# A change to a kernel

A Trainium2 kernel in Tile. Each change is traced through the code before it is run; then its result is given, and at the end why.

## The inputs

From the reference program:

~~~python
D_MODEL = 1024
BATCH = 1
SEQ = 256
DEPTH = 2
PLE_DIM = 256
N_HEADS = 16
HEAD_DIM = 64
ATT_DIM = N_HEADS * HEAD_DIM
NSA_KV_HEADS = 4
NSA_KV_DIM = NSA_KV_HEADS * HEAD_DIM
CMP_BLOCK = 32
CMP_STRIDE = 16
CMP_HIDDEN = 256
SEL_BLOCK = 64
SEL_TOPN = 16
WINDOW = 512
NSA_Q_BLOCK = 64
NSA_PROJ = ATT_DIM + 6 * NSA_KV_DIM + 3 * N_HEADS
MOBA_KV_HEADS = 4
MOBA_KV_DIM = MOBA_KV_HEADS * HEAD_DIM
MOBA_BLOCK = 256
MOBA_TOPK = 3
MOBA_Q_BLOCK = 16
N_GROUPS = 4
EXPERTS_PER_GROUP = 8
N_EXPERTS = N_GROUPS * EXPERTS_PER_GROUP
TOPK_IN_GROUP = 2
D_EXPERT = 128
NORM_EPS = 1e-6
FORCED_SCORE = 1e9
kernel_name = 'hybrid_nsa_moba_yoco_hmoe'
_drawn_inputs = setup_inputs
def setup_inputs(seed: int = 0) -> dict:
    key = jax.random.key(seed)
    keys = iter(jax.random.split(key, 40))
    def nrm(shape, scale):
        return jax.random.normal(next(keys), shape, jnp.float32) * scale
    def gain(shape):
        return 1.0 + 0.05 * jax.random.normal(next(keys), shape, jnp.float32)
    n_a = (DEPTH + 1) // 2
    n_b = DEPTH - n_a
    cmp_in = CMP_BLOCK * HEAD_DIM
    return {
        'x': nrm((BATCH, SEQ, D_MODEL), 1.0),
        'p': nrm((DEPTH, BATCH, SEQ, PLE_DIM), 1.0),
        'ln_mix': gain((DEPTH, D_MODEL)),
        'ln_ffn': gain((DEPTH, D_MODEL)),
        'ln_ple': gain((DEPTH, D_MODEL)),
        'a_w_in': nrm((n_a, D_MODEL, NSA_PROJ), D_MODEL ** -0.5),
        'a_q_norm': gain((n_a, HEAD_DIM)),
        'a_k_norm': gain((n_a, 3, HEAD_DIM)),
        'a_ck_pos': nrm((n_a, CMP_BLOCK, HEAD_DIM), 0.1),
        'a_ck_w1': nrm((n_a, cmp_in, CMP_HIDDEN), cmp_in ** -0.5),
        'a_ck_w2': nrm((n_a, CMP_HIDDEN, HEAD_DIM), CMP_HIDDEN ** -0.5),
        'a_cv_pos': nrm((n_a, CMP_BLOCK, HEAD_DIM), 0.1),
        'a_cv_w1': nrm((n_a, cmp_in, CMP_HIDDEN), cmp_in ** -0.5),
        'a_cv_w2': nrm((n_a, CMP_HIDDEN, HEAD_DIM), CMP_HIDDEN ** -0.5),
        'a_w_out': nrm((n_a, ATT_DIM, D_MODEL), ATT_DIM ** -0.5),
        'kv_norm': gain((D_MODEL,)),
        'w_kv_shared': nrm((D_MODEL, 2 * MOBA_KV_DIM), D_MODEL ** -0.5),
        'k_norm_shared': gain((HEAD_DIM,)),
        'b_w_q': nrm((n_b, D_MODEL, ATT_DIM), D_MODEL ** -0.5),
        'b_q_norm': gain((n_b, HEAD_DIM)),
        'b_w_out': nrm((n_b, ATT_DIM, D_MODEL), ATT_DIM ** -0.5),
        'moe_w_group': nrm((DEPTH, D_MODEL, N_GROUPS), D_MODEL ** -0.5),
        'moe_b_group': nrm((DEPTH, N_GROUPS), 0.01),
        'moe_w_expert': nrm((DEPTH, D_MODEL, N_EXPERTS), D_MODEL ** -0.5),
        'moe_b_expert': nrm((DEPTH, N_EXPERTS), 0.01),
        'moe_w_gate': nrm((DEPTH, N_EXPERTS, D_MODEL, D_EXPERT), D_MODEL ** -0.5),
        'moe_w_up': nrm((DEPTH, N_EXPERTS, D_MODEL, D_EXPERT), D_MODEL ** -0.5),
        'moe_w_down': nrm((DEPTH, N_EXPERTS, D_EXPERT, D_MODEL), D_EXPERT ** -0.5),
        'ple_w_proj': nrm((DEPTH, PLE_DIM, D_MODEL), PLE_DIM ** -0.5),
        'ple_w_gate': nrm((DEPTH, D_MODEL, D_MODEL), D_MODEL ** -0.5),
    }
def setup_inputs(seed=0):
    import zlib
    import numpy as np
    out = dict(_drawn_inputs(seed))
    spreads = {}
    factors = {'ln_ple': 2.695,
     'a_ck_pos': 4.077,
     'k_norm_shared': 3.149,
     'b_q_norm': 2.904,
     'moe_b_expert': 3.093}
    for name, (base, spread) in spreads.items():
        noise = np.random.default_rng([zlib.crc32(name.encode()), seed]).standard_normal(out[name].shape)
        drawn = base * np.exp(spread * noise) if base else spread * noise
        out[name] = jnp.asarray(drawn.astype(out[name].dtype))
    for name, factor in factors.items():
        out[name] = (out[name] * factor).astype(out[name].dtype)
    return out
~~~

## The kernel

This version passes the check below. Parts that the changes do not touch are left out, as marked.

~~~python
from contextlib import ExitStack
from functools import partial
import concourse.bass as bass
import concourse.tile as tile
from concourse import mybir
from concourse.masks import make_identity
from concourse._compat import with_exitstack
F32 = mybir.dt.float32
F32R = mybir.dt.float32r
BF16 = mybir.dt.bfloat16
I32 = mybir.dt.int32
U32 = mybir.dt.uint32
AF = mybir.ActivationFunctionType
ALU = mybir.AluOpType
AX = mybir.AxisListType
P = 128
S = 256
D = 1024
NT = S // P
NK = D // P
H = 16
HD = 64
NE = 32
NG = 4
CAP = 32
EXP_LN = "natural_log_exp_and_others"
SIGMOID = "sigmoid_and_others"
NCMP = 15
EPS = 1e-6
BIG = 1e30
RING_KB = 103
SKIP = 1 << 20
SLOPE = [2.0 ** (-8.0 * (i + 1) / H) for i in range(H)]
@with_exitstack
def hybrid_kernel(ctx: ExitStack, tc: tile.TileContext, I: dict, out: bass.AP, dbg=None):
    nc = tc.nc
    dbg = dbg or {}
    cp = ctx.enter_context(tc.tile_pool(name="const", bufs=1))
    big = ctx.enter_context(tc.tile_pool(name="big", bufs=1))
    wk = ctx.enter_context(tc.tile_pool(name="work", bufs=2))
    sm = ctx.enter_context(tc.tile_pool(name="small", bufs=2))
    ring = ctx.enter_context(tc.tile_pool(name="wring", bufs=1)).ring(RING_KB * 1024)
    ps = ctx.enter_context(tc.tile_pool(name="psum", bufs=4, space=bass.MemoryType.PSUM))
    uid = [0]
    def nm(s):
        uid[0] += 1
        return f"{s}_{uid[0]}"
    def pa(shape, dt=F32):
        return ps.tile(shape, dt, tag="pa", name=nm("pa"))
    def pb(shape, dt=F32):
        return ps.tile(shape, dt, tag="pb", name=nm("pb"))
    def bt(tag, shape, dt=F32):
        return big.tile(shape, dt, tag=tag, name=nm(tag))
    def wt(tag, shape, dt=F32, bufs=None):
        return wk.tile(shape, dt, tag=tag, name=nm(tag), bufs=bufs)
    def st(tag, shape, dt=F32, bufs=None):
        return sm.tile(shape, dt, tag=tag, name=nm(tag), bufs=bufs)
    flip = [0]
    def copy_any(o, i):
        flip[0] ^= 1
        if flip[0]:
            nc.vector.tensor_copy(o, i)
        else:
            nc.scalar.copy(o, i)
    def act_tables(name, ins):
        with tc.issue_after(ins.ins):
            nc.scalar.preload_act_table_set(name)
    def dump(name, ap):
        if name in dbg:
            nc.sync.dma_start(dbg[name], ap)
    def load(shape, parts, name):
        t = ring.tile(shape, F32, name=nm(name))
        for o, src in parts(t):
            nc.sync.dma_start(o, src)
        return t
    def wrows(w, c0, c1):
        return w[:, c0:c1].rearrange("(p k) n -> p k n", k=NK)
    def load_cols(w, c0, c1, name, parts=1):
        kk = NK // parts
        return load([P, NK, c1 - c0],
                    lambda t: [(t[:, i * kk:(i + 1) * kk], wrows(w, c0, c1)[:, i * kk:(i + 1) * kk])
                               for i in range(parts)], name)
    nc.scalar.preload_act_table_set(EXP_LN)
    h = cp.tile([P, NT, D], F32, name="h")
# ... lines 85 to 87 left out
    class Weights:
        def __init__(self, w, c0, c1, g, paired=False):
            self.n, self.g, self.paired, self.t = c1 - c0, g, paired, {}
            self.raw = [load([P, 2, self.n], lambda t, k=k: [(t, wrows(w, c0, c1)[:, k:k + 2])], "raw")
                        for k in range(0, NK, 2)]
        def prep(self, k1):
            for k in range(len(self.t), min(k1, NK)):
                w = ring.tile([P, 2, self.n], F32R, name=nm("wsp"))
                src, hi, lo, g = self.raw[k // 2][:, k % 2, :], w[:, 0], w[:, 1], self.g[:, k:k + 1]
                if self.paired:
                    nc.scalar.activation(pairs(hi), src.rearrange("p (b i d) -> p i b d", b=2, d=HD), AF.Copy, scale=g)
                    for b in range(2):
                        o = pairs(lo)[:, :, b, :]
                        nc.vector.scalar_tensor_tensor(o, src[:, b * 256:(b + 1) * 256].rearrange("p (i d) -> p i d", d=HD),
                                                       g, pairs(hi)[:, :, b, :].bitcast(F32), ALU.mult, ALU.subtract)
                else:
                    nc.scalar.activation(hi, src, AF.Copy, scale=g)
                    nc.vector.scalar_tensor_tensor(lo, src, g, hi.bitcast(F32), ALU.mult, ALU.subtract)
                self.t[k] = w
    def pairs(x):
        return x.rearrange("p (i b d) -> p i b d", b=2, d=HD)
    g_mix = cp.tile([P, 2, NK], F32, name="g_mix")
    B_c = Weights(w_in, 1024, 1536, g_mix[:, 0, :])
    nc.scalar.dma_start(g_mix, I["ln_mix"].rearrange("l (p k) -> p l k", k=NK))
    prow = cp.tile([32, P], F32, name="prow")
    for j, n in enumerate("kv"):
        nc.scalar.dma_start(prow[16 * j:16 * j + 16, :], I[f"a_c{n}_pos"][0].rearrange("(l two) d -> l (two d)", two=2))
    hrow = cp.tile([6, 2, HD], F32, name="hrow")
    for r0, src in ((0, I["a_k_norm"][0]), (3, I["a_q_norm"]), (4, I["b_q_norm"]), (5, I["k_norm_shared"][None, :])):
        n = src.shape[0]
        nc.scalar.dma_start(hrow[r0:r0 + n], src[:, None, :].to_broadcast([n, 2, HD]))
    ident = cp.tile([P, P], F32, name="ident")
    make_identity(nc, ident)
    eps_c = cp.tile([P, 1], F32, name="eps_c")
    nc.vector.memset(eps_c, EPS)
    blk1 = cp.tile([P, P], F32, name="blk1")
# ... lines 124 to 127 left out
    for n in "kv":
        t2 = cp.tile([P, 2, HD], F32, name=f"w2{n}")
        nc.gpsimd.dma_start(t2, I[f"a_c{n}_w2"][0].rearrange("(c p) n -> p c n", p=P))
        w2.append(t2)
    islp = cp.tile([P, 8], F32, name="islp")
    slp = cp.tile([P, 16], F32, name="slp")
# ... lines 134 to 138 left out
    d_q0 = cp.tile([P, P], F32, name="d_q0")
    d_q1 = cp.tile([P, S], F32, name="d_q1")
# ... lines 141 to 146 left out
    d_c = cp.tile([P, NT, 16], F32, name="d_c")
# ... lines 148 to 153 left out
    bsel = cp.tile([P, 4], F32, name="bsel")
# ... lines 155 to 159 left out
    bm = cp.tile([P, 2], F32, name="bm")
    nc.vector.tensor_reduce(bm[:, 0:1], bsel, AX.X, ALU.add)
    nc.vector.tensor_scalar(bm[:, 1:2], bm[:, 0:1], -1.0, 1.0, ALU.mult, ALU.add)
    hg = cp.tile([P, 6], F32, name="hg")
    pt = pb([P, 6])
    nc.tensor.transpose(pt, hrow.rearrange("r a b -> r (a b)"), ident[0:6, 0:6])
    nc.vector.tensor_copy(hg, pt)
    pos = cp.tile([P, 32], F32, name="pos")
    pt = pb([P, 32])
    nc.tensor.transpose(pt, prow, ident[0:32, 0:32])
    nc.vector.tensor_copy(pos, pt)
    qg = []
    for l in range(2):
        q_ = cp.tile([P, 8], F32, name=f"qg{l}")
        nc.vector.tensor_scalar(q_, islp, hg[:, 3 + l:4 + l], None, ALU.mult)
        qg.append(q_)
    g_ffn = cp.tile([P, 2, NK], F32, name="g_ffn")
    g_ple = cp.tile([P, 2, NK], F32, name="g_ple")
    g_kv = cp.tile([P, NK], F32, name="g_kv")
    wr = cp.tile([P, 2, NK, NE + NG], F32, name="wr")
    rb = cp.tile([P, 2, NE + NG], F32, name="rb")
    def late_constants():
        nc.gpsimd.dma_start(g_ffn, I["ln_ffn"].rearrange("l (p k) -> p l k", k=NK))
        for l in range(2):
            nc.gpsimd.dma_start(wr[:, l, :, 0:NE], I["moe_w_expert"][l].rearrange("(p k) e -> p k e", k=NK))
            nc.gpsimd.dma_start(wr[:, l, :, NE:NE + NG], I["moe_w_group"][l].rearrange("(p k) e -> p k e", k=NK))
        nc.gpsimd.dma_start(rb[:, :, 0:NE], I["moe_b_expert"].partition_broadcast(P))
        nc.gpsimd.dma_start(rb[:, :, NE:NE + NG], I["moe_b_group"].partition_broadcast(P))
        nc.gpsimd.dma_start(g_ple, I["ln_ple"].rearrange("l (p k) -> p l k", k=NK))
        nc.gpsimd.dma_start(g_kv, I["kv_norm"].rearrange("(p k) -> p k", k=NK))
    iota_e = cp.tile([P, NE], F32, name="iota_e")
    iota_s = cp.tile([P, CAP], F32, name="iota_s")
    iota_t = cp.tile([P, S], F32, name="iota_t")
    tok = cp.tile([P, NT], F32, name="tok")
    before = cp.tile([P, P], BF16, name="before")
    ones = cp.tile([P, P], BF16, name="ones")
    smask = cp.tile([P, 2, 4], F32, name="smask")
    row0 = cp.tile([P, 2], F32, name="row0")
    def moe_constants():
        nc.gpsimd.iota(row0, pattern=[[NE * P, 2]], base=SKIP, channel_multiplier=1,
                       allow_small_or_imprecise_dtypes=True)
        nc.gpsimd.iota(iota_e, pattern=[[1, NE]], base=0, channel_multiplier=0, allow_small_or_imprecise_dtypes=True)
        nc.gpsimd.iota(iota_s, pattern=[[1, CAP]], base=1, channel_multiplier=0, allow_small_or_imprecise_dtypes=True)
        nc.gpsimd.iota(iota_t, pattern=[[1, S]], base=1, channel_multiplier=0, allow_small_or_imprecise_dtypes=True)
        nc.gpsimd.iota(tok, pattern=[[P, NT]], base=1, channel_multiplier=1, allow_small_or_imprecise_dtypes=True)
        nc.gpsimd.memset(before, 1.0)
        nc.gpsimd.affine_select(before, before, pattern=[[1, P]], compare_op=ALU.is_gt, fill=0.0,
                                base=0, channel_multiplier=-1)
        nc.gpsimd.memset(ones, 1.0)
        nc.gpsimd.memset(smask, 1.0)
        nc.gpsimd.affine_select(smask, smask, pattern=[[0, 2], [-32, 4]], compare_op=ALU.is_ge, fill=0.0,
                                base=0, channel_multiplier=1)
        nc.gpsimd.affine_select(smask, smask, pattern=[[0, 2], [32, 4]], compare_op=ALU.is_ge, fill=0.0,
                                base=31, channel_multiplier=-1)
        nc.gpsimd.tensor_tensor(wr, wr, g_ffn[:, :, :, None].to_broadcast([P, 2, NK, NE + NG]), ALU.mult)
    last_act = []
    def columns(t):
        return h[:, t, :].rearrange("q (p k) -> q k p", k=NK)
    def inv_rms(t, ss, rstd):
        junk = wt("sq", [P, D], BF16)
        nc.scalar.activation(junk, h[:, t, :], AF.Square, accum_out=ss[:, t:t + 1])
        nc.scalar.activation(rstd[:, t:t + 1], ss[:, t:t + 1], AF.Ln, scale=1.0 / D, bias=eps_c)
        last_act.append(nc.scalar.activation(rstd[:, t:t + 1], rstd[:, t:t + 1], AF.Exp, scale=-0.5))
    def norm_T(pp=None, lo="XB"):
        pp = pp or pb
        xh = bt("XA", [P, NK, S], F32R)
        xl = bt(lo, [P, NK, S], F32R)
        ss = st("ss", [P, NT])
        rstd = st("rstd", [P, NT])
        for t in range(NT):
            ts_ = slice(t * P, (t + 1) * P)
            inv_rms(t, ss, rstd)
            dg = st("dg", [P, P])
            nc.vector.tensor_scalar(dg, ident, rstd[:, t:t + 1], None, ALU.mult)
            for k0 in range(0, NK, 4):
                pt = pp([P, 4, P])
                for k in range(4):
                    nc.tensor.matmul(pt[:, k, :], columns(t)[:, k0 + k, :], dg, start=True, stop=True)
                split(xh[:, k0:k0 + 4, ts_], xl[:, k0:k0 + 4, ts_], pt)
        return xh, xl
    def head_norm(src, gains):
        n = src.shape[1]
        sq = wt("sq", [P, n, S])
        nc.scalar.activation(sq, src, AF.Square)
        pss = pb([P, n, S])
        nc.tensor.matmul(pss, blk1, sq, start=True, stop=True)
        rs = wt("rs", [P, n, S])
        nc.scalar.activation(rs, pss, AF.Ln, scale=1.0 / HD, bias=eps_c)
        nc.scalar.activation(rs, rs, AF.Exp, scale=-0.5)
        for j in range(n):
            nc.vector.scalar_tensor_tensor(rs[:, j, :], src[:, j, :], gains[j], rs[:, j, :], ALU.mult, ALU.mult)
        return rs
    HALF = [slice(b * HD, (b + 1) * HD) for b in range(2)]
    def stack_q(v, qs):
        for b in range(2):
            hi = qs[HALF[b], :, b, :]
            nc.scalar.copy(hi, v[HALF[b]])
            nc.vector.tensor_tensor(qs[HALF[1 - b], :, b, :], v[HALF[b]], hi.bitcast(F32), ALU.subtract)
    def stack_k(v, k1, k2):
        for b in range(2):
            hi = k1[HALF[b], :, b, :]
            nc.scalar.copy(hi, v[HALF[b]])
            nc.vector.tensor_tensor(k2[HALF[b]], v[HALF[b]], hi.bitcast(F32), ALU.subtract)
            nc.scalar.copy(k1[HALF[1 - b], :, b, :], v[HALF[b]])
    def split(hi, lo, src):
        nc.scalar.copy(hi, src)
        nc.vector.tensor_tensor(lo, src, hi.bitcast(F32), ALU.subtract)
    def chain(w, use):
        for k in range(NK):
            w.prep(k + 3)
            wt_ = w.t.pop(k)
            w.t[k] = None
            use(k, wt_[:, 0], wt_[:, 1])
    def mm3(o, a, b, first, last):
        nc.tensor.matmul(o, a[0], b[0], start=first, stop=False)
        nc.tensor.matmul(o, a[0], b[1], start=False, stop=False)
        nc.tensor.matmul(o, a[1], b[0], start=False, stop=last)
    def feature_major(pts, k, w, x):
        for j, pt in enumerate(pts):
            for c in range(2):
                cs = slice((2 * j + c) * P, (2 * j + c + 1) * P)
                mm3(pt[:, c, :], [v[:, cs] for v in w], [v[:, k, :] for v in x], k == 0 and c == 0, k == NK - 1 and c == 1)
    def token_major(pts, k, w, x):
        for t, pt in enumerate(pts):
            mm3(pt, [v[:, k, t * P:(t + 1) * P] for v in x], w, k == 0, k == NK - 1)
    def proj_q(w, a, x, tag, g, nxt=None, use=None):
        pts = [pa([P, 2, S]) for _ in range(2)]
        chain(w, lambda k, *hl: feature_major(pts, k, hl, x))
        if nxt:
            nxt.prep(4)
        qs = bt(tag, [P, 4, 2, S], F32R)
        for j in range(2):
            c = 4 * a + 2 * j
            v = head_norm(pts[j], [g[:, c:c + 1], g[:, c + 1:c + 2]])
            stack_q(v, qs[:, 2 * j:2 * j + 2])
            if use:
                use(a, j, v)
        return qs
    def scores(c, nbr, qs, k1, k2, gates=None):
        a, i = divmod(c, 4)
        raw = []
        for b in range(2):
            q, sl = qs[a][:, i, b, :], HALF[b]
            s1 = pb([P, nbr, S])
            nc.tensor.matmul(s1, q[:, P:S], k1[:, a, b], start=True, stop=False)
            nc.tensor.matmul(s1, q[sl, P:S], k2[sl, a], start=False, stop=True)
            s0 = pb([P, nbr, P])
            nc.tensor.matmul(s0, q[:, 0:P], k1[:, a, b, :, 0:P], start=True, stop=False)
            nc.tensor.matmul(s0, q[sl, 0:P], k2[sl, a, :, 0:P], start=False, stop=True)
            raw.append((s0, s1))
        ws = []
        for b in range(2):
            hh = 8 * a + 4 * b + i
            s0, s1 = raw[b]
            p1 = wt("p1", [P, nbr, S], bufs=4)
            p0 = wt("p0", [P, nbr, P], bufs=4)
            mx = st("mx", [P, NT, nbr], bufs=4)
            sums = st("sums", [P, NT, nbr], bufs=4)
            for t, (pt_, st_, dt_) in enumerate(((p0, s0, d_q0), (p1, s1, d_q1))):
                for br in range(nbr):
                    nc.vector.tensor_tensor_reduce(pt_[:, br, :], st_[:, br, :], dt_, -SLOPE[hh], 3e38,
                                                   ALU.add, ALU.min, accum_out=mx[:, t, br:br + 1])
                    nc.scalar.activation(pt_[:, br, :], pt_[:, br, :], AF.Exp, bias=mx[:, t, br:br + 1],
                                         scale=-1.0, accum_out=sums[:, t, br:br + 1])
            cf = st("cf", [P, NT, nbr], bufs=4)
            nc.vector.reciprocal(cf, sums)
            if gates is not None:
                nc.vector.tensor_tensor(cf, cf, gates[:, :, 3 * hh + 1:3 * hh + 3], ALU.mult)
            for t, pt_ in enumerate((p0, p1)):
                for br in range(nbr):
                    nc.vector.tensor_scalar(pt_[:, br, :], pt_[:, br, :], cf[:, t, br:br + 1], None, ALU.mult)
            ws.append((p0, p1))
        return ws
    def values(c, nbr, ws, V, oT, cmp=None):
        a, i = divmod(c, 4)
        pts = []
        for b in range(2):
            p0, p1 = ws[b]
            ta = pa([P, nbr, S])
            tb = pa([P, nbr, P])
            for br in range(nbr):
                nc.tensor.transpose(ta[:, br, 0:P], p0[:, br, :], ident)
                nc.tensor.transpose(ta[:, br, P:S], p1[:, br, 0:P], ident)
                nc.tensor.transpose(tb[:, br, :], p1[:, br, P:S], ident)
            pta = wt("pta", [P, nbr, S])
            ptb = wt("ptb", [P, nbr, P])
            copy_any(pta, ta)
            copy_any(ptb, tb)
            pts.append((pta, ptb))
        po = pa([P, S])
        if cmp is not None:
            pcT, vblk = cmp
            rw = slice(32 * i, 32 * i + 32)
            nc.tensor.matmul(po, vblk[rw, a, :], pcT[rw, a, :], start=True, stop=False)
        def pv(b, kb, br, r0, r1, start, stop):
            g = 2 * a + b
            src = pts[b][0][:, br, r0:r1] if kb == 0 else pts[b][1][:, br, :]
            nc.tensor.matmul(po[b * HD:(b + 1) * HD, r0:r1], V[:, kb, br, g * HD:(g + 1) * HD], src,
                             start=start, stop=stop)
        if cmp is not None:
            for br in range(nbr):
                for b in range(2):
                    pv(b, 1, br, P, S, False, False)
            for br in range(nbr):
                for b in range(2):
                    pv(b, 0, br, 0, S, False, br == nbr - 1)
        else:
            for b in range(2):
                pv(b, 0, 0, 0, P, True, True)
            for b in range(2):
                pv(b, 0, 0, P, S, True, False)
            for b in range(2):
                pv(b, 1, 0, P, S, False, True)
        split(oT[a][:, 0, i, :], oT[a][:, 1, i, :], po)
    def attend(fill, nbr, qs, k1, k2, V, oT, gates=None, cmp=None):
        ws = scores(0, nbr, qs, k1, k2, gates)
        for c in range(8):
            fill(c)
            nxt = scores(c + 1, nbr, qs, k1, k2, gates) if c < 7 else None
            values(c, nbr, ws, V, oT, cmp)
            ws = nxt
    def load_wout(w, a, name):
        return load([P, 4, D], lambda t: [
            (t[b * HD:(b + 1) * HD], w[a * 512 + b * 256:a * 512 + (b + 1) * 256, :]
             .rearrange("(i j) n -> j i n", j=HD)) for b in range(2)], name)
    def out_w(wo, n, i):
        w = ring.tile([P, 2, 512], F32R, name=nm("wsp"))
        split(w[:, 0], w[:, 1], wo[:, i, n * 512:(n + 1) * 512])
        return w
    def out_proj(oT, ws, t, n):
        pt = pa([P, 512])
        for i in range(4):
            mm3(pt, [oT[:, x, i, t * P:(t + 1) * P] for x in range(2)], [ws[i][:, x] for x in range(2)], i == 0, i == 3)
        hs = h[:, t, n * 512:(n + 1) * 512]
        nc.vector.tensor_tensor(hs, hs, pt, ALU.add)
    gm0 = g_mix[:, 0, :]
    B_s = [Weights(w_in, 1536, 2048, gm0)]
    xs = norm_T()
    B_c.prep(4)
    xc = bt("X5", [P, 2, 4, 272])
    blk = bt("X2", [P, 2, 16, 4, 16])
    nc.gpsimd.memset(xc[:, :, :, 256:272], 0.0)
    pts = [pa([P, 2, S]) for _ in range(2)]
    chain(B_c, lambda k, *hl: feature_major(pts, k, hl, xs))
    B_s[0].prep(4)
    for j in range(2):
        pt = pts[j]
        nc.vector.tensor_copy(xc[0:HD, j, 0:4:2, 1:257], pt[0:HD])
        nc.vector.tensor_copy(xc[HD:P, j, 1:4:2, 0:256], pt[HD:P])
        nc.scalar.copy(xc[0:HD, j, 1:4:2, 1:257], pt[HD:P])
        nc.scalar.copy(xc[HD:P, j, 0:4:2, 0:256], pt[0:HD])
        win = xc[:, j, :, 1:257].rearrange("p g (n l) -> p g n l", l=16)
        for half in range(2):
            n_ = 16 - half
            ls = slice(8 * half, 8 * half + 8)
            nc.vector.tensor_tensor(blk[:, j, ls, :, 0:n_],
                                    win[:, :, half:half + n_, 0:16:2].rearrange("p g n l -> p l g n"),
                                    pos[:, 16 * j + 8 * half:16 * j + 8 * half + 8, None, None]
                                    .to_broadcast([P, 8, 4, n_]), ALU.add)
        nc.gpsimd.memset(blk[:, j, 8:16, :, 15:16], 0.0)
    k1 = bt("X3", [P, 2, 2, 2, S], F32R)
    k2 = bt("X5", [P, 2, 2, S], F32R)
    keep = bt("X4", [P, 2048])
    V = keep[:, 0:1024].rearrange("p (t r n) -> p t r n", t=2, r=2)
    gates = bt("gates", [P, NT, 48])
    def kv_branch(br, nxt):
        pk = pa([P, 2, S])
        n = B_s[br].n
        pv = [pa([P, n - 256]) for t in range(NT)]
        def use(k, *hl):
            feature_major([pk], k, hl, xs)
            token_major(pv, k, [v[:, 256:n] for v in hl], xs)
        chain(B_s[br], use)
        nxt()
        stack_k(head_norm(pk, [hg[:, 1 + br:2 + br]] * 2), k1[:, :, :, br], k2[:, :, br])
        for t in range(NT):
            copy_any(V[:, t, br, :], pv[t][:, 0:256])
            if br == 1:
                nc.scalar.activation(gates[:, t, :], pv[t][:, 256:304], AF.Exp, scale=-1.0)
    w1 = [load([P, 16, 256], lambda t, w=w: [(t, I[w][0].rearrange("(l p) n -> p l n", p=P))], w)
          for w in ("a_ck_w1", "a_cv_w1")]
    B_s.append(Weights(w_in, 2048, 2608, gm0))
    kv_branch(0, lambda: None)
    ph1 = pa([P, 256])
    for lp in range(16):
        for j in range(2):
            nc.tensor.matmul(ph1[j * HD:(j + 1) * HD, :], blk[:, j, lp, :, :], w1[j][:, lp, :],
                             start=(lp == 0), stop=(lp == 15))
    hxu = wt("p1", [P, 2, 256], bufs=4)
    hx, hu = hxu[:, 0], hxu[:, 1]
    nc.vector.tensor_copy(hx, ph1)
# ... lines 451 to 456 left out
    nc.vector.tensor_tensor(hx, hx, hu, ALU.mult)
    B_q = [Weights(w_in, a * 512, (a + 1) * 512, gm0, True) for a in range(2)]
    kv_branch(1, lambda: B_q[0].prep(4))
    nc.vector.tensor_scalar(gates, gates, 1.0, None, ALU.add)
    nc.vector.reciprocal(gates, gates)
    gw = wt("p1", [P, 2, 256], bufs=4)
    gT = gw[:, 0].rearrange("p (c n) -> p c n", c=2)
    for c in range(2):
        pt = pb([P, P])
        nc.tensor.transpose(pt, hx[:, c * P:(c + 1) * P], ident)
        copy_any(gT[:, c, :], pt)
    kblk = keep[:, 1024:1088].rearrange("p (a b n) -> p a b n", a=2, b=2)
    vblk = keep[:, 1088:1344].rearrange("p (a n) -> p a n", a=2)
# ... lines 470 to 473 left out
    nc.gpsimd.memset(kblk, 0.0)
    pk = pb([P, HD])
    for c in range(2):
        nc.tensor.matmul(pk, w2d[:, c], gT[:, c, 0:HD], start=(c == 0), stop=(c == 1))
    kcT = st("kcT", [P, HD], bufs=1)
    sqc = st("sqc", [P, HD], bufs=1)
    nc.scalar.activation(sqc, pk, AF.Square)
    pkn = pb([P, HD])
    nc.tensor.matmul(pkn, blk1, sqc, start=True, stop=True)
    nc.scalar.activation(sqc, pkn, AF.Ln, scale=1.0 / HD, bias=eps_c)
    nc.scalar.activation(sqc, sqc, AF.Exp, scale=-0.5)
    nc.vector.scalar_tensor_tensor(kcT, pk, hg[:, 0:1], sqc, ALU.mult, ALU.mult)
    kc4 = kcT.rearrange("p (a b n) -> p a b n", a=2, b=2)
    for b in range(2):
        nc.vector.tensor_copy(kblk[b * HD:(b + 1) * HD, :, b, :], kc4[b * HD:(b + 1) * HD, :, b, :])
    gV = wt("rs", [P, 2, 2, 4, 32])
    for a in range(2):
        nc.vector.tensor_copy(gV[:, a], gT[:, :, 64 + 32 * a:96 + 32 * a][:, :, None, :].to_broadcast([P, 2, 4, 32]))
        pv = pb([P, HD])
        for c in range(2):
            nc.tensor.matmul(pv, gV[:, a, c], w2[1][:, c, :], start=(c == 0), stop=(c == 1))
        for b in range(2):
            nc.vector.tensor_scalar(vblk[:, a, b * HD:(b + 1) * HD], pv, bm[:, b:b + 1], None, ALU.mult)
    sc = {}
    def cmp_raw(a, j, v):
        if j == 0:
            sc[a] = pa([P, NT, 4, 32])
        for t in range(NT):
            for i in range(2):
                nc.tensor.matmul(sc[a][:, t, 2 * j + i, :], v[:, i, t * P:(t + 1) * P], kblk[:, a], start=True, stop=True)
        if j == 1:
            pc, sc[a] = sc[a], wt("p1", [P, NT, 8, 16], bufs=4)
            for t in range(NT):
                s_ = sc[a][:, t]
                nc.vector.tensor_tensor(s_, pc[:, t].rearrange("p i (b n) -> p (i b) n", b=2),
                                        d_c[:, t, None, :].to_broadcast([P, 8, 16]), ALU.add)
                nc.vector.tensor_tensor(s_, s_, slp[:, 8 * a:8 * a + 8, None].to_broadcast([P, 8, 16]), ALU.mult)
    qs = [proj_q(B_q[0], 0, xs, "X2", qg[0], B_q[1], cmp_raw)]
    def cmp_scores(a):
        s_ = sc[a]
        cm = st("cm", [P, NT, 8], bufs=1)
        cf = st("cfc", [P, NT, 8], bufs=1)
        s2 = s_.rearrange("p t h n -> p (t h) n")
        cm2 = cm.rearrange("p t h -> p (t h)")
        cf2 = cf.rearrange("p t h -> p (t h)")
        nc.vector.tensor_reduce(cm2, s2, AX.X, ALU.max)
        nc.vector.tensor_scalar(cm2, cm2, -1e25, None, ALU.max)
        nc.vector.tensor_tensor(s2, s2, cm2[:, :, None].to_broadcast([P, 16, 16]), ALU.subtract)
        nc.scalar.activation(s2, s2, AF.Exp)
        nc.vector.tensor_reduce(cf2, s2, AX.X, ALU.add)
        nc.vector.tensor_scalar(cf2, cf2, 1e-30, None, ALU.max)
        nc.vector.reciprocal(cf2, cf2)
        gc = gates[:, :, 24 * a:24 * a + 24].rearrange("p t (b i j) -> p t i b j", b=2, i=4)
        for t in range(NT):
            c4 = cf[:, t].rearrange("p (i b) -> p i b", i=4)
            nc.vector.tensor_tensor(c4, c4, gc[:, t, :, :, 0], ALU.mult)
        nc.vector.tensor_tensor(s2, s2, cf2[:, :, None].to_broadcast([P, 16, 16]), ALU.mult)
        pt = pb([P, S])
        for t in range(NT):
            nc.tensor.transpose(pt[:, t * P:(t + 1) * P], s_[:, t], ident)
        copy_any(pcT[:, a, :], pt)
    late_constants()
    wo = [load_wout(I["a_w_out"][0], a, "w_o") for a in range(2)]
    oT = []
    cmp_scores(0)
    ow_ = {}
    def fill_a(c):
        if c == 0:
            qs.append(proj_q(B_q[1], 1, xs, "XA", qg[0], None, cmp_raw))
            oT.append(bt("XB", [P, 2, 4, S], F32R))
            cmp_scores(1)
        if c == 2:
            moe_constants()
        if c == 4:
            oT.append(bt("X2", [P, 2, 4, S], F32R))
        if c in (3, 5):
            n = (c - 3) // 2
            ow_[n] = [out_w(wo[0], n, i) for i in range(4)]
        if c > 3:
            out_proj(oT[0], ow_[(c - 4) // 2], c % 2, (c - 4) // 2)
        if c == 7:
            for n in range(2):
                ow_[n] = [out_w(wo[1], n, i) for i in range(4)]
    attend(fill_a, 2, qs, k1, k2, V, oT, gates, (pcT, vblk))
    def tail(oT, ow_, t, n):
        out_proj(oT, ow_[n], t, n)
    tail_a = partial(tail, oT[1], ow_)
    def silu_mul(gp, u, rs, cw):
        m, n = gp.shape
        sg = wt("p0", [P, n], bufs=4)[0:m]
        us = wt("ptb", [P, n])[0:m]
        o = wt("p0", [P, n], bufs=4)[0:m]
        sig = nc.scalar.activation(sg, gp, AF.Sigmoid, scale=rs)
        last_act.append(sig)
        nc.scalar.activation(us, u, AF.Copy, scale=cw)
        nc.vector.tensor_tensor(o, gp, us, ALU.mult)
        nc.vector.tensor_tensor(o, o, sg, ALU.mult)
        return o
    def load_pproj(l):
        return (load([P, NT, 256], lambda t: [(t, I["p"][l, 0].rearrange("(t p) d -> p t d", p=P))], "pr"),
                load([P, 2, D], lambda t: [(t, I["ple_w_proj"][l].rearrange("(c p) d -> p c d", p=P))], "wp"))
    def ple_proj(pr, wp):
        pT = wt("sq", [P, 2, S])
        for c in range(2):
            pt = pb([P, S])
            for t in range(NT):
                nc.tensor.transpose(pt[:, t * P:(t + 1) * P], pr[:, t, c * P:(c + 1) * P], ident)
            copy_any(pT[:, c, :], pt)
        o = bt("XB", [P, NT, D])
        for t in range(NT):
            for n in range(2):
                pj = pb([P, 512])
                for c in range(2):
                    nc.tensor.matmul(pj, pT[:, c, t * P:(t + 1) * P], wp[:, c, n * 512:(n + 1) * 512],
                                     start=(c == 0), stop=(c == 1))
                copy_any(o[:, t, n * 512:(n + 1) * 512], pj)
        return o
    def moe(l, out_proj_tail, prefetch):
        gf = g_ffn[:, l, :]
        wgus, wds = {}, {}
        def load_group(j):
            wgus[j], wds[j] = [], []
            for i in range(4):
                e = 4 * j + i
                if j == 0 and i < 2:
                    w = bt("XAXB"[2 * i:2 * i + 2], [P, 2, NK, P])
                else:
                    w = ring.tile([P, 2, NK, P], F32, name=nm("wgu"))
                for x, src in enumerate(("moe_w_gate", "moe_w_up")):
                    nc.sync.dma_start(w[:, x], I[src][l, e].rearrange("(p k) f -> p k f", k=NK))
                wgus[j].append(w)
            for u in range(2):
                e = 4 * j + 2 * u
                wds[j].append(load([P, 2, D], lambda t, e=e: [(t, I["moe_w_down"][l, e:e + 2]
                                                               .rearrange("e f d -> f e d"))], "wd"))
        hT = bt("X5", [P, NK, S])
        ss = st("ss", [P, NT])
        rstd = st("rstd", [P, NT])
# ... lines 612 to 615 left out
        def route(t):
            ts_ = slice(t * P, (t + 1) * P)
            inv_rms(t, ss, rstd)
            for k0 in range(0, NK, 4):
                pt = pb([P, 4, P])
                for k in range(4):
                    nc.tensor.transpose(pt[:, k, :], columns(t)[:, k0 + k, :], ident)
                if k0:
                    nc.scalar.copy(hT[:, k0:k0 + 4, ts_], pt)
                else:
                    nc.vector.tensor_copy(hT[:, k0:k0 + 4, ts_], pt)
            pl = pb([NE + NG, P])
            for k in range(NK):
                nc.tensor.matmul(pl, wr[:, l, k, :], hT[:, k, ts_], start=(k == 0), stop=(k == NK - 1))
# ... lines 630 to 665 left out
        A = st("A", [P, NT, NE], bufs=1)
# ... lines 667 to 677 left out
        G = bt("X2", [P, NT, NE + 1, CAP], F32R)
        def place(e0, e1):
            nc.vector.tensor_tensor(G[:, :, e0:e1, :], rank[:, :, e0:e1, None].to_broadcast([P, NT, e1 - e0, CAP]),
                                    iota_s[:, None, None, :].to_broadcast([P, NT, e1 - e0, CAP]), ALU.is_equal)
# ... lines 682 to 702 left out
        def slots(j):
            return xgs[(j + 1) // 2], 0 if j % 2 or not j else 128
# ... lines 705 to 732 left out
        R = st("R", [P, NT, 8, 12], F32R, bufs=1)
# ... lines 734 to 766 left out
        srsx = st("srsx", [CAP, 1], bufs=1)
        def rows_of(src, o):
            rows = I[src].rearrange("l e d f -> (l e d f)").rearrange("(r n) -> r n", n=D)
            nc.gpsimd.memset(o, 0.0)
            nc.gpsimd.indirect_dma_start(out=o, out_offset=None, in_=rows,
                                         in_offset=bass.IndirectOffsetOnAxis(ap=rowi[:, 0:1], axis=0),
                                         bounds_check=2 * NE * P - 1, oob_is_err=False)
# ... lines 774 to 834 left out
        def hidden(j):
            m = P if j < 8 else CAP
            gu = gus[j]
            rs, cw_ = (srs[:, j:j + 1], cws[:, j:j + 1]) if j < 8 else (srsx, cwx)
            gus[j] = (gu, silu_mul(gu[0:m, 0, :], gu[0:m, 1, :], rs, cw_))
        def down(j, first, last):
            gu, hid = gus.pop(j)
            wd = wds.pop(j)
# ... lines 843 to 848 left out
            def scatter(t, n, ysx):
                for x in range(2):
                    nc.tensor.matmul(y[t][n], gt[0:m, t * P:(t + 1) * P], ysx[x][0:m],
                                     start=(first and x == 0), stop=(last and x == 1))
# ... lines 853 to 867 left out
        def leftover():
# ... lines 869 to 875 left out
            with tc.For_i(0, rv):
# ... lines 877 to 891 left out
                for t in range(NT):
# ... lines 893 to 906 left out
                    hid = silu_mul(gu[:, 0, :], gu[:, 1, :], rstd[:, t:t + 1], cc)
                    nc.tensor.transpose(gu[:, 2, :], hid, ident)
                    hT = wt("hT", [P, P])
                    nc.vector.tensor_copy(hT, gu[:, 2, :])
                    for n in range(2):
                        nc.tensor.matmul(y[t][n], hT, od[:, n * 512:(n + 1) * 512], start=False, stop=False)
        wdx = []
        gate_up(0)
# ... lines 915 to 919 left out
        for j in range(8):
# ... lines 921 to 924 left out
            if j == 6:
                banks = [pb([P, 512]) for _ in range(2)]
                rv = nc.values_load(noveri[0:1, 0:1], min_val=0, max_val=NE)
                with tc.If(rv > 0):
# ... lines 929 to 931 left out
            if j < 7:
# ... lines 933 to 936 left out
                if j == 4:
                    gather(4)
                    wdx.append(bt("XA", [P, 1, D]))
                    rows_of("moe_w_down", wdx[0][:, 0, :])
                if j == 5:
# ... lines 942 to 944 left out
            if j == 5:
                down(8, False, False)
        act_tables(EXP_LN, last_act[-1])
        for t in range(NT):
            for n in range(2):
                hs = h[:, t, n * 512:(n + 1) * 512]
                nc.vector.tensor_tensor(hs, hs, y[t][n], ALU.add)
        return pj, later
    def load_ple(l):
        return [Weights(I["ple_w_gate"][l], n * 512, (n + 1) * 512, g_ple[:, l, :]) for n in range(2)]
    def ple(l, pj, B, final):
        xs = norm_T(pa, "X5")
        act_tables(SIGMOID, last_act[-1])
        for n in range(2):
            pts = [pa([P, 512]) for _ in range(NT)]
            chain(B[n], lambda k, *hl: token_major(pts, k, hl, xs))
            if n == 0:
                B[1].prep(4)
            for t in range(NT):
                sg = wt("p1", [P, 512], bufs=4)
                last_act.append(nc.scalar.activation(sg, pts[t], AF.Sigmoid))
                cs = slice(n * 512, (n + 1) * 512)
                nc.vector.tensor_tensor(sg, sg, pj[:, t, cs], ALU.mult)
# ... lines 968 to 971 left out
            act_tables(EXP_LN, last_act[-1])
    pj, B_p = moe(0, tail_a, lambda: load_ple(0))
    B_p[0].prep(2)
    gm1 = g_mix[:, 1, :]
    B_kv = Weights(I["w_kv_shared"], 0, 512, g_kv)
    dump("h2", h)
    ple(0, pj, B_p, False)
    dump("h3", h)
    B_kv.prep(4)
    B_q = [Weights(I["b_w_q"][0], a * 512, (a + 1) * 512, gm1, True) for a in range(2)]
    xs = norm_T()
    k1 = bt("X3", [P, 2, 2, 1, S], F32R)
    k2 = bt("X5", [P, 2, 1, S], F32R)
    V = bt("X4", [P, 2, 1, 256])
    pk = pa([P, 2, S])
    pv = [pa([P, 256]) for t in range(NT)]
    def use_kv(k, *hl):
        feature_major([pk], k, hl, xs)
        token_major(pv, k, [v[:, 256:512] for v in hl], xs)
    chain(B_kv, use_kv)
    B_q[0].prep(4)
    stack_k(head_norm(pk, [hg[:, 5:6]] * 2), k1[:, :, :, 0], k2[:, :, 0])
    for t in range(NT):
        copy_any(V[:, t, 0, :], pv[t])
    oT = []
    qs = [proj_q(B_q[0], 0, xs, "X2", qg[1], B_q[1])]
    wo = [load_wout(I["b_w_out"][0], a, "w_ob") for a in range(2)]
    ow_ = {}
    def fill_b(c):
        if c == 0:
            qs.append(proj_q(B_q[1], 1, xs, "XA", qg[1]))
            oT.append(bt("XB", [P, 2, 4, S], F32R))
        if c == 4:
            oT.append(bt("X2", [P, 2, 4, S], F32R))
        if c in (3, 5):
            n = (c - 3) // 2
            ow_[n] = [out_w(wo[0], n, i) for i in range(4)]
        if c > 3:
            out_proj(oT[0], ow_[(c - 4) // 2], c % 2, (c - 4) // 2)
        if c == 7:
            for n in range(2):
                ow_[n] = [out_w(wo[1], n, i) for i in range(4)]
    attend(fill_b, 1, qs, k1, k2, V, oT)
    pj, B_p = moe(1, partial(tail, oT[1], ow_), lambda: load_ple(1))
    B_p[0].prep(2)
    dump("h5", h)
    ple(1, pj, B_p, True)
_INS = ['x', 'p', 'ln_mix', 'ln_ffn', 'ln_ple', 'a_w_in', 'a_q_norm', 'a_k_norm', 'a_ck_pos', 'a_ck_w1', 'a_ck_w2',
        'a_cv_pos', 'a_cv_w1', 'a_cv_w2', 'a_w_out', 'kv_norm', 'w_kv_shared', 'k_norm_shared', 'b_w_q', 'b_q_norm',
        'b_w_out', 'moe_w_group', 'moe_b_group', 'moe_w_expert', 'moe_b_expert', 'moe_w_gate', 'moe_w_up',
        'moe_w_down', 'ple_w_proj', 'ple_w_gate']
def kernel(**inputs):
# ... lines 1024 to 1026 left out
    from concourse.bass_utils import run_bass_kernel_spmd as _run
    nc = _bacc.Bacc("TRN2", target_bir_lowering=False, num_devices=1)
    arrays, aps = {}, {}
    for name in _INS:
        a = _np.ascontiguousarray(inputs[name])
        arrays[f"in_{name}_dram"] = a
        aps[name] = nc.dram_tensor(f"in_{name}_dram", a.shape, mybir.dt.from_np(a.dtype), kind="ExternalInput").ap()
    out = nc.dram_tensor("out_0_dram", (1, S, D), F32, kind="ExternalOutput").ap()
    with _tile.TileContext(nc) as tc:
        hybrid_kernel(tc, aps, out)
    r = _run(nc, [arrays], core_ids=[0])
    return r.results[0]["out_0_dram"]
~~~

## The check

Each version is built for the chip and then run in the instruction-level simulator with its race detector on. The run must end, and the outputs must be finite and agree with the reference within bounds. A version can fail by a data race, a semaphore race, a deadlock, NaN or inf, wrong values, a read of memory that it has not written, or a refusal by the build. The simulator fills memory that was never written with NaN and refuses most reads of bytes that still belong to an earlier tile. Tile gives a tile its slot at its first write; tiles of one tag take their slots in the order in which the code first writes them, while other ready work may be reordered; a deadlock over slots is found when the kernel is built.

## Change 1, to the kernel above

~~~diff
--- before.py
+++ after.py
@@ -261,9 +261,9 @@
             nc.scalar.copy(hi, v[HALF[b]])
             nc.vector.tensor_tensor(k2[HALF[b]], v[HALF[b]], hi.bitcast(F32), ALU.subtract)
             nc.scalar.copy(k1[HALF[1 - b], :, b, :], v[HALF[b]])
-    def split(hi, lo, src):
+    def split(hi, lo, src, eng=nc.vector):
         nc.scalar.copy(hi, src)
-        nc.vector.tensor_tensor(lo, src, hi.bitcast(F32), ALU.subtract)
+        eng.tensor_tensor(lo, src, hi.bitcast(F32), ALU.subtract)
     def chain(w, use):
         for k in range(NK):
             w.prep(k + 3)
@@ -288,24 +288,33 @@
         if nxt:
             nxt.prep(4)
         qs = bt(tag, [P, 4, 2, S], F32R)
-        for j in range(2):
+        def finish(j):
             c = 4 * a + 2 * j
             v = head_norm(pts[j], [g[:, c:c + 1], g[:, c + 1:c + 2]])
             stack_q(v, qs[:, 2 * j:2 * j + 2])
             if use:
                 use(a, j, v)
-        return qs
+        if a == 0:
+            finish(0)
+            finish(1)
+        return qs, finish
     def scores(c, nbr, qs, k1, k2, gates=None):
         a, i = divmod(c, 4)
         raw = []
         for b in range(2):
             q, sl = qs[a][:, i, b, :], HALF[b]
-            s1 = pb([P, nbr, S])
+            if nbr == 1:
+                s01 = pb([P, 3, P])
+                s1, s0 = s01[:, None, 0:2].rearrange("p r a n -> p r (a n)"), s01[:, 2:3]
+                first, last = False, True
+            else:
+                s1 = pb([P, nbr, S])
+                s00 = pb([P, 2, nbr, P]) if b == 0 else s00
+                s0, first, last = s00[:, b], b == 0, b == 1
             nc.tensor.matmul(s1, q[:, P:S], k1[:, a, b], start=True, stop=False)
-            nc.tensor.matmul(s1, q[sl, P:S], k2[sl, a], start=False, stop=True)
-            s0 = pb([P, nbr, P])
-            nc.tensor.matmul(s0, q[:, 0:P], k1[:, a, b, :, 0:P], start=True, stop=False)
-            nc.tensor.matmul(s0, q[sl, 0:P], k2[sl, a, :, 0:P], start=False, stop=True)
+            nc.tensor.matmul(s1, q[sl, P:S], k2[sl, a], start=False, stop=nbr == 2)
+            nc.tensor.matmul(s0, q[:, 0:P], k1[:, a, b, :, 0:P], start=first, stop=False)
+            nc.tensor.matmul(s0, q[sl, 0:P], k2[sl, a, :, 0:P], start=False, stop=last)
             raw.append((s0, s1))
         ws = []
         for b in range(2):
@@ -327,7 +336,7 @@
                 nc.vector.tensor_tensor(cf, cf, gates[:, :, 3 * hh + 1:3 * hh + 3], ALU.mult)
             for t, pt_ in enumerate((p0, p1)):
                 for br in range(nbr):
-                    nc.vector.tensor_scalar(pt_[:, br, :], pt_[:, br, :], cf[:, t, br:br + 1], None, ALU.mult)
+                    (nc.vector if t or nbr == 1 else nc.gpsimd).tensor_scalar(pt_[:, br, :], pt_[:, br, :], cf[:, t, br:br + 1], None, ALU.mult)
             ws.append((p0, p1))
         return ws
     def values(c, nbr, ws, V, oT, cmp=None):
@@ -343,8 +352,8 @@
                 nc.tensor.transpose(tb[:, br, :], p1[:, br, P:S], ident)
             pta = wt("pta", [P, nbr, S])
             ptb = wt("ptb", [P, nbr, P])
-            copy_any(pta, ta)
-            copy_any(ptb, tb)
+            nc.scalar.copy(pta, ta)
+            nc.vector.tensor_copy(ptb, tb)
             pts.append((pta, ptb))
         po = pa([P, S])
         if cmp is not None:
@@ -374,9 +383,14 @@
     def attend(fill, nbr, qs, k1, k2, V, oT, gates=None, cmp=None):
         ws = scores(0, nbr, qs, k1, k2, gates)
         for c in range(8):
-            fill(c)
+            fin = fill(c)
             nxt = scores(c + 1, nbr, qs, k1, k2, gates) if c < 7 else None
+            if fin and 0:
+                fin(0)
             values(c, nbr, ws, V, oT, cmp)
+            if fin:
+                fin(0)
+                fin(1)
             ws = nxt
     def load_wout(w, a, name):
         return load([P, 4, D], lambda t: [
@@ -384,7 +398,7 @@
              .rearrange("(i j) n -> j i n", j=HD)) for b in range(2)], name)
     def out_w(wo, n, i):
         w = ring.tile([P, 2, 512], F32R, name=nm("wsp"))
-        split(w[:, 0], w[:, 1], wo[:, i, n * 512:(n + 1) * 512])
+        split(w[:, 0], w[:, 1], wo[:, i, n * 512:(n + 1) * 512], nc.gpsimd)
         return w
     def out_proj(oT, ws, t, n):
         pt = pa([P, 512])
@@ -502,13 +516,13 @@
             for i in range(2):
                 nc.tensor.matmul(sc[a][:, t, 2 * j + i, :], v[:, i, t * P:(t + 1) * P], kblk[:, a], start=True, stop=True)
         if j == 1:
-            pc, sc[a] = sc[a], wt("p1", [P, NT, 8, 16], bufs=4)
+            pc, sc[a] = sc[a], wt("sq", [P, NT, 8, 16])
             for t in range(NT):
                 s_ = sc[a][:, t]
                 nc.vector.tensor_tensor(s_, pc[:, t].rearrange("p i (b n) -> p (i b) n", b=2),
                                         d_c[:, t, None, :].to_broadcast([P, 8, 16]), ALU.add)
                 nc.vector.tensor_tensor(s_, s_, slp[:, 8 * a:8 * a + 8, None].to_broadcast([P, 8, 16]), ALU.mult)
-    qs = [proj_q(B_q[0], 0, xs, "X2", qg[0], B_q[1], cmp_raw)]
+    qs = [proj_q(B_q[0], 0, xs, "X2", qg[0], B_q[1], cmp_raw)[0]]
     def cmp_scores(a):
         s_ = sc[a]
         cm = st("cm", [P, NT, 8], bufs=1)
@@ -528,21 +542,27 @@
             c4 = cf[:, t].rearrange("p (i b) -> p i b", i=4)
             nc.vector.tensor_tensor(c4, c4, gc[:, t, :, :, 0], ALU.mult)
         nc.vector.tensor_tensor(s2, s2, cf2[:, :, None].to_broadcast([P, 16, 16]), ALU.mult)
+    def cmp_weights(a):
         pt = pb([P, S])
         for t in range(NT):
-            nc.tensor.transpose(pt[:, t * P:(t + 1) * P], s_[:, t], ident)
+            nc.tensor.transpose(pt[:, t * P:(t + 1) * P], sc[a][:, t], ident)
         copy_any(pcT[:, a, :], pt)
     late_constants()
     wo = [load_wout(I["a_w_out"][0], a, "w_o") for a in range(2)]
     oT = []
     cmp_scores(0)
+    cmp_weights(0)
     ow_ = {}
     def fill_a(c):
         if c == 0:
-            qs.append(proj_q(B_q[1], 1, xs, "XA", qg[0], None, cmp_raw))
+            q_, fin = proj_q(B_q[1], 1, xs, "XA", qg[0], None, cmp_raw)
+            qs.append(q_)
             oT.append(bt("XB", [P, 2, 4, S], F32R))
+            return fin
+        if c == 1:
             cmp_scores(1)
         if c == 2:
+            cmp_weights(1)
             moe_constants()
         if c == 4:
             oT.append(bt("X2", [P, 2, 4, S], F32R))
@@ -994,12 +1014,15 @@
     for t in range(NT):
         copy_any(V[:, t, 0, :], pv[t])
     oT = []
-    qs = [proj_q(B_q[0], 0, xs, "X2", qg[1], B_q[1])]
+    qs = [proj_q(B_q[0], 0, xs, "X2", qg[1], B_q[1])[0]]
     wo = [load_wout(I["b_w_out"][0], a, "w_ob") for a in range(2)]
     ow_ = {}
     def fill_b(c):
         if c == 0:
-            qs.append(proj_q(B_q[1], 1, xs, "XA", qg[1]))
+            q_, fin = proj_q(B_q[1], 1, xs, "XA", qg[1])
+            fin(0)
+            fin(1)
+            qs.append(q_)
             oT.append(bt("XB", [P, 2, 4, S], F32R))
         if c == 4:
             oT.append(bt("X2", [P, 2, 4, S], F32R))
~~~

### Trace

1. The diff, hunk by hunk.
- `split`: new `eng` argument for the subtract.
- `proj_q`: the loop becomes `finish(j)`, run at once only for `a == 0`; `pts` (tag pa) stay live until it runs.
- `scores`: for nbr 1, `s1` and `s0` share one pb tile `s01`; for nbr 2, both `s0` share `s00`; start and stop flags change.
- `scores` scaling: `p0` is scaled on GpSimd when nbr is 2.
- `values`: fixed engines for the `ta` and `tb` copies.
- `attend`: `fin(0)`, `fin(1)` run after `values(c)`; `if fin and 0` is dead.
- `out_w`: the subtract goes to GpSimd, output F32R.
- `cmp_raw`: SBUF `sc[a]` moves from tag p1 (4 bufs) to tag sq (2 bufs).
- `cmp_scores` splits off `cmp_weights`; a = 1 runs at c = 1 and c = 2.
- `fill_b`: both `fin` calls run at once.

2. `s01`, nbr 1. The tile is 3 x 128 x 4 = 1536 bytes, one bank. `s1` is columns 0 to 255 with shape [P, 1, 256], and `s0` is columns 256 to 383 with shape [P, 1, 128]. Does `s0` with `start=False` add onto stale data? The Trainium skill, "PSUM — Partial Sum Buffer", states that a first matmul clears the written bits over the whole bank on the quadrants it writes, and that a later group on disjoint columns then overwrites. The first `s1` matmul has `start=True` and writes 128 partitions. The first `s0` matmul therefore overwrites, and the second adds.

3. `s00`, nbr 2. The tile is 2 x 2 x 128 x 4 = 2048 bytes, one bank. At b = 0, `first` is True and clears the bank's bits; columns 0 to 255 take two matmuls. At b = 1 the `s1` start falls in another tile, so another bank. `s00[:, 1]` then finds clear bits on columns 256 to 511, overwrites and adds. The name `s00` is bound at b = 0 before b = 1 uses it. A call now takes three pb tiles, or two for nbr 1, out of four slots. The page warns that two engines in one bank collide. All writers are TensorE matmuls traced before the VectorE readers, and Tile orders same-bank accesses within a tile.

4. Tag pa at c = 0 of the first `attend`, four slots. Before it, `scores(0)` uses pb only. The `pts` and `sc[0]` of a = 0 have all their readers traced earlier, so those slots come free.
- `fill_a(0)`: `chain` writes `pts[0]` and `pts[1]`, slots 1 and 2. Their readers in `head_norm` now come after `values(0)`.
- `values(0)`, b = 0: `ta` takes slot 3 and `tb` slot 4. The copies into `pta`, `ptb` free both.
- b = 1: `ta`, `tb` reuse those two. The copies need the second slots of tags pta and ptb, and bufs is 2.
- `po` takes a freed slot. Its matmuls need `vblk`, `pcT[:, 0]`, `V` and the copies of both b, all traced earlier.

5. Does the release of `po` depend on anything later? `split(oT[0]...)` is the first write of the new XB tile (bufs 1). The previous XB tile is `xl`, whose last readers are the `chain(B_q[1])` matmuls in `fill_a(0)`. Of tag pa, those need only `pts`, which hold slots. So `po` is freed without `fin`.

6. `fin(0)` and `fin(1)`. `cmp_raw(1, 0)` writes `sc[1] = pa(...)` with at most `pts[0]`, `pts[1]` and `po` live, which makes four. `stack_q` first writes the new XA tile, and the old one, `xh`, is last read by the same chain. `pss` takes a pb slot. `scores(1)` holds three until its VectorE readers run. Those need p1 and p0 slots: `ws(0)` holds two of each and `ws(1)` takes two, against bufs 4. The other p1 tiles before the first `attend` are `hxu` and `gw`. `gT` is read before `attend`. `pcT` is defined in left-out lines 470 to 473, so its tile is not known; the diff removes one p1 tenant and adds none in this window. The pb queue drains.

7. Tag sq, two slots, in write order: `sq`(a0, j0), `sq`(a0, j1), `sc[0]`, `sq`(a1, j0), `sq`(a1, j1), `sc[1]`, then `junk` in `route`. Each `sq` is released by its `pss` matmul. `sc[0]` is last read in `cmp_weights(0)`, before `attend`. `sc[1]` is written at the end of c = 0 and last read in `cmp_weights(1)` at c = 2. Between them `scores`, `values` and `cmp_scores` allocate no sq tile. The tile is 2 x 8 x 16 x 4 = 1024 bytes, below the 2048 of `sq`, so SBUF does not grow.

8. Moved reads, by trip.
- `qs[1]` is written at c = 0 and first read by `scores(4)`, traced at c = 3.
- `pcT[:, 1]` is written at c = 2 and first read by `values(4)`, where a = 1.
- `cmp_scores(1)` at c = 1 reads `sc[1]` after `fin(1)` rebinds it to the SBUF tile.
- `cmp_weights(1)` transposes the tile that `cmp_scores(1)` scaled in place through `s2`.
- At c = 7 `fill_a` returns None and `nxt` is None. The early `return fin` at c = 0 skips nothing, since every later branch needs c of at least 1.
Every first read has a writer traced before it.

9. GpSimd operands. `p0` and `cf` are SBUF float32 tiles, and `cf[:, 0, br:br + 1]` is a per-partition scalar. With t = 0 and nbr 2 only `p0` goes there. In `out_w`, `wo` and `w` are ring tiles in SBUF. The Trainium skill, "GPSIMD Engine Reference", bars this engine from PSUM; the `split` calls on `po` and `pt` keep the default VectorE. It also warns that consecutive instructions do not order the cores. Here input and output share partitions and neighbouring instructions touch other columns or tiles, and `hi` comes from ScalarE through a dependency Tile tracks. Whether a GpSimd `tensor_tensor` may write F32R, the Trainium skill does not say. This remains open and cannot be settled from the printed lines.

10. `values` copies and layer 2. `ta` and `tb` are separate pa tiles, so ScalarE and VectorE read different banks. Both engines may read PSUM. In `fill_b`, `fin(0)` and `fin(1)` run in the old order and the function returns None, so the pa pattern there is unchanged.

11. Weighing. No fault is certain on any schedule. The riskiest new access is the `start=False` first write of `s0`, closed by the `start=True` matmul into `s1` in the same bank and by `first = b == 0` for `s00`. The pa count peaks at four and drains. The remaining risks are a build refusal of the GpSimd F32R output or a refusal of the shared-bank flags, then a slot cycle through unseen lines. The forecast is a pass.

Verdict before the run: it passes the check (chance of passing: 66 in 100).

### Result

The version failed with a data race.

~~~text
PsumBankConflict: PSUM bank conflict (core 0): PE WRITE(pb_122_1000) and the earlier PE WRITE(pb_122_1000) both use PSUM bank 1, partitions 0-31, and nothing orders them: the earlier instruction is PE instruction #523 and engine PE is only synchronized with PE instructions through #491. PSUM collision: two Tensor Engine matmuls from different row tiles (stationary operands at SBUF partitions 0 and 64, tiling mode 64x128) write the same PSUM bank quadrant (partitions 0-127 and 0-127) without ordering. The PE array runs different row tiles of one tiling mode concurrently; on trn2 this is NRT error 1004 (PSUM_COLLISION) at 4 or more fp32 columns per matmul and silently wrong sums at 1-2 columns.
Prior Instruction I-1004 :  PE Matmult out=[dt.float32@pb_122_1000_set:[[512, 128], [1, 256]]] in=[dt.float32r@X5_40_400_set:[[1024, 64], [256, 2], [1, 128]], dt.float32r@X2_107_927_set:[[2048, 64], [1, 128]]] start_tensor_calc=False stop_tensor_calc=False tile_size=(64, 128) tile_position=(0, 0) 
Current Instruction I-1009 :  PE Matmult out=[dt.float32@pb_122_1000_set+256:[[512, 128], [1, 256]]] in=[dt.float32r@X5_40_400_set+65536:[[1024, 64], [256, 2], [1, 128]], dt.float32r@X2_107_927_set+131328:[[2048, 64], [1, 128]]] start_tensor_calc=False stop_tensor_calc=True tile_size=(64, 128) tile_position=(64, 0)  update:S[PE_49]+=6
~~~

## Trying a fix

Both accesses are TensorE writes to `pb_122_1000`, the shared `s00`. I-1004 is the second `s0` matmul at b = 0: `q[sl, 0:P]`, `k2[sl, a, :, 0:P]` with `sl` rows 0 to 63, columns 0 to 255. I-1009 is its b = 1 twin, rows 64 to 127, column offset 256; 65536 is 64 rows of 1024 and 131328 is 64 x 2048 + 256. Step 3 proved the flags and columns right but passed over the row tiles: queue order does not separate (0, 0) from (64, 0), and the check does not count the full-row matmul between as ordering. The line making `s00` for both b is at fault. A repair must give each row tile its own bank. `s01` stays: its two 64-row matmuls share one `sl`.

~~~diff
--- before.py
+++ after.py
@@ -310,6 +310,5 @@
             else:
                 s1 = pb([P, nbr, S])
-                s00 = pb([P, 2, nbr, P]) if b == 0 else s00
-                s0, first, last = s00[:, b], b == 0, b == 1
+                s0, first, last = pb([P, nbr, P]), True, True
             nc.tensor.matmul(s1, q[:, P:S], k1[:, a, b], start=True, stop=False)
             nc.tensor.matmul(s1, q[sl, P:S], k2[sl, a], start=False, stop=nbr == 2)
~~~

With nbr 2, each `s0` again has its own pb tile and closes its own group, so rows 0 and 64 never write one bank while live. A call takes four pb tiles instead of three, filling all four slots as the original did. The new risk is `pss` in the deferred `fin` waiting behind `scores(1)`; its VectorE readers need only free p0, p1 and `mx` slots. A later value or slot fault hidden so far remains possible, but a pass is likely. Chance of passing: 85 in 100.

The patched version passed the check.

The run confirms that separate `s0` tiles clear the reported collision and that no second fault shows in the simulator; the patched version was not run on a chip. It cures the fault and gives up the bank shared by both `s0` at nbr 2; `s01` and the rest of the change stay. "A repair must give each row tile its own bank" is too strong: a wait between the two writes would also do.

## Why change 1 failed

The rule is in the message, and the Trainium skill, "PSUM — Partial Sum Buffer", agrees: different row tiles of one tiling mode must not write the same 32-partition quadrant of one bank at once, and software has to synchronise them.

Before the change each b had its own `s0 = pb([P, nbr, P])`, so the 64-row matmuls of the two halves wrote different tiles, and each PSUM tile is padded to a bank.

Overlap on a chip gives error 1004. Two 128-row matmuls stand between this pair; whether they prevent overlap there was not run.

The trace in hindsight. Step 3 went wrong: "All writers are TensorE matmuls traced before the VectorE readers, and Tile orders same-bank accesses within a tile." It assumed that this ordering covers two TensorE writes. They get queue order only, which is not enough across row tiles. The step cited the collision warning for two engines, but missed the row-tile warning on the same page.

The printed `HALF` and `q, sl = qs[a][:, i, b, :], HALF[b]` were enough to show it. Step 11 then ranked `start=False` as the riskiest access and forecast a pass.

Step 2 holds. The open point of step 9, GpSimd writing F32R, is settled for this check: the failing version built, and the patched version passes with `out_w` unchanged.

To carry over. When a change packs several matmul outputs into one PSUM tile, list the row count, the operand start partition and the output partitions of every matmul that writes it. Matmuls from different row tiles of one tiling mode that write the same quadrant of a bank need separate banks, or a wait or an explicit drain between them, whatever the start flags say.
